# A change to a kernel

A Trainium2 kernel in raw Bass. Each change is traced through the code before it is run; then its result is given, and at the end why.

## The inputs

From the reference program:

~~~python
D_MODEL = 1024
BATCH = 1
SEQ = 256
DEPTH = 1
N_BRANCH = 4
BRANCH_W = D_MODEL // 4
POOL_WINDOWS = (2, 4, 8, 16)
POOL_GROUPS = len(POOL_WINDOWS)
POOL_GW = BRANCH_W // POOL_GROUPS
SG_HEADS = 4
SG_CHUNK = 128
SG_HD = BRANCH_W // SG_HEADS
CONV_WIDTH = 31
ATT_HEADS = 4
ATT_HD = BRANCH_W // ATT_HEADS
ATT_BLOCK = 128
COL_SIZES = (
    BRANCH_W,
    2 * BRANCH_W,
    2 * BRANCH_W,
    BRANCH_W,
    BRANCH_W,
    BRANCH_W,
    ATT_HEADS,
    N_BRANCH * D_MODEL,
)
COL_TOTAL = int(sum(COL_SIZES))
COL_SPLITS = tuple(int(i) for i in np.cumsum(COL_SIZES)[:-1])
N_EXPERTS = 64
TOP_K = 6
N_GROUPS = 8
TOPK_GROUPS = 4
EXPERT_FF = 256
SHARED_FF = 256
ROUTE_SCALE = 2.5
MOE_CHUNK = 128
EPS = 1e-6
N_MOD = 6
kernel_name = "hybrid_pool_sgmlp_conformer_fox_moe_adaln"
_drawn_inputs = setup_inputs
def setup_inputs(seed: int = 0) -> dict:
    key = jax.random.key(seed)
    ks = jax.random.split(key, 32)
    f32 = jnp.float32
    n = lambda i, shape: jax.random.normal(ks[i], shape, dtype=f32)
    L, D, E = DEPTH, D_MODEL, N_EXPERTS
    return {
        "x": n(0, (BATCH, SEQ, D)),
        "c": n(1, (BATCH, D)),
        "w_in": n(2, (L, D, COL_TOTAL)) * D ** -0.5,
        "b_f": 3.0 + 0.5 * n(3, (L, ATT_HEADS)),
        "pool_w": n(4, (L, POOL_GROUPS, POOL_GW, POOL_GW)) * POOL_GW ** -0.5,
        "pool_scale": 1.0 + 0.1 * n(5, (L, BRANCH_W)),
        "sg_ln_g": 1.0 + 0.1 * n(6, (L, BRANCH_W)),
        "sg_ln_b": 0.02 * n(7, (L, BRANCH_W)),
        "sg_w": n(8, (L, SG_HEADS, SG_CHUNK, SG_CHUNK)) * (0.5 * SG_CHUNK ** -0.5),
        "sg_b": 1.0 + 0.1 * n(9, (L, SG_HEADS, SG_CHUNK)),
        "conv_w": n(10, (L, CONV_WIDTH, BRANCH_W)) * CONV_WIDTH ** -0.5,
        "conv_b": 0.02 * n(11, (L, BRANCH_W)),
        "conv_ln_g": 1.0 + 0.1 * n(12, (L, BRANCH_W)),
        "conv_ln_b": 0.02 * n(13, (L, BRANCH_W)),
        "w_branch": n(14, (L, N_BRANCH, BRANCH_W, D)) * BRANCH_W ** -0.5,
        "w_out": n(15, (L, D, D)) * D ** -0.5,
        "mix_norm_g": 1.0 + 0.1 * n(16, (L, D)),
        "ffn_norm_g": 1.0 + 0.1 * n(17, (L, D)),
        "ada_w": n(18, (L, D, N_MOD * D)) * (0.5 * D ** -0.5),
        "ada_b": 0.02 * n(19, (L, N_MOD * D)),
        "router_w": n(20, (L, D, E)) * D ** -0.5,
        "router_bias": 0.01 * n(21, (L, E)),
        "exp_w1": n(22, (L, E, D, EXPERT_FF)) * D ** -0.5,
        "exp_w3": n(23, (L, E, D, EXPERT_FF)) * D ** -0.5,
        "exp_w2": n(24, (L, E, EXPERT_FF, D)) * EXPERT_FF ** -0.5,
        "shared_w1": n(25, (L, D, SHARED_FF)) * D ** -0.5,
        "shared_w3": n(26, (L, D, SHARED_FF)) * D ** -0.5,
        "shared_w2": n(27, (L, SHARED_FF, D)) * SHARED_FF ** -0.5,
        "final_norm_g": 1.0 + 0.1 * n(28, (D,)),
    }
def setup_inputs(seed=0):
    import zlib
    import numpy as np
    out = dict(_drawn_inputs(seed))
    spreads = {}
    factors = {'sg_ln_g': 3.095, 'sg_ln_b': 26.535, 'conv_b': 3.527, 'conv_ln_b': 3.761}
    for name, (base, spread) in spreads.items():
        noise = np.random.default_rng([zlib.crc32(name.encode()), seed]).standard_normal(out[name].shape)
        drawn = base * np.exp(spread * noise) if base else spread * noise
        out[name] = __import__('jax').numpy.asarray(drawn.astype(out[name].dtype))
    for name, factor in factors.items():
        out[name] = (out[name] * factor).astype(out[name].dtype)
    return out
~~~

## The kernel

This version passes the check below. Parts that the changes do not touch are left out, as marked.

~~~python
from contextlib import ExitStack
import concourse.bass as bass
from concourse import mybir
F32 = mybir.dt.float32
I32 = mybir.dt.int32
BF16 = mybir.dt.bfloat16
ALU = mybir.AluOpType
ACT = mybir.ActivationFunctionType
AX = mybir.AxisListType.X
P = 128
D = 1024
T = 256
TB = T // P
KD = D // P
BW = 256
NB = 4
HEADS = 4
HD = BW // HEADS
TAPS = 31
E = 64
TOPK = 6
GROUPS = 8
TOPG = 4
ROUTE_SCALE = 2.5
FF = 256
CAP = 64
PAIRS = E // 2
MAX_PASS = T // CAP
EPS = 1e-6
NEG = -1e30
COL = {"pool": 0, "sg_u": 256, "sg_v": 512, "conv_a": 768, "conv_g": 1024, "q": 1280, "k": 1536,
       "v": 1792, "f": 2048, "gate": 2052}
RING_PAIRS = 2
SLOTS = 6 * RING_PAIRS
UNIT = 2048
MIX = ["conv_g", "conv_a", "q", "k", "v", "sg_v", "sg_u", "pool"]
CONV_AT = 4
LAG = 3
N_GATE = 16
def unit_plan():
    units = [("ada", i) for i in range(8)] + [("mix", i) for i in range(8)]
    for g in range(N_GATE):
        if g % 4 == 3:
            units.append(("branch", g // 4))
        units += [("gate", g), ("ada", 8 + g)]
    units += [("out", i) for i in range(4)] + [("sw1", 0), ("sw3", 0), ("sw2", 0)]
    return units
UNITS = unit_plan()
SLOT = {u: i % SLOTS for i, u in enumerate(UNITS)}
BEFORE = {u: UNITS[i - SLOTS] for i, u in enumerate(UNITS) if i >= SLOTS}
FILLS = {u: i // SLOTS for i, u in enumerate(UNITS)}
CONST = {"ident": 128, "rows4": 128, "bias_sel": 24 * 32, "upper": 128, "strict": 128, "ones": 256,
         "mask": 384, "inv": 512, "iota": 64, "thr": 3}
C_AT, C_W = {}, 0
# ... lines 55 to 57 left out
C_EARLY = C_AT["upper"]
PARAM = {"c": 8, "mix_g": 8, "pool_scale": 2, "conv_b": 2, "conv_g": 2, "conv_beta": 2,
         "conv_w": 2 * TAPS, "b_f": 1}
P_AT, P_W = {}, 0
# ... lines 62 to 64 left out
MISC = {"wf": KD * HEADS, "sg_w": HEADS * P, "pool_w": 2 * P, "sg_g": BW, "sg_beta": BW, "sg_bias": 2 * T}
M_AT, M_W = {}, 0
# ... lines 67 to 69 left out
OUT_BANK = [6, 7, 4, 5]
def decoder_layer(nc, a, out):
    with ExitStack() as ctx:
        def sb(name, shape, dt=F32):
            return ctx.enter_context(nc.sbuf_tensor(name, shape, dt))
        def sem(name):
            return ctx.enter_context(nc.semaphore(name))
        def carver(region, size):
            at = [0]
            def carve(*shape, parts=P):
                n = 1
                for d in shape:
                    n *= d
                flat = region[0:parts, at[0]:at[0] + n]
                at[0] += n
                assert at[0] <= size, (at[0], size)
                if len(shape) == 1:
                    return flat
                names = "abcd"[:len(shape)]
                pattern = "p (" + " ".join(names) + ") -> p " + " ".join(names)
                return flat.rearrange(pattern, **{x: d for x, d in zip(names, shape)})
            return carve
# ... lines 92 to 114 left out
        wsum = sb("wsum", [P, TB])
# ... lines 116 to 119 left out
        def mi(name, pattern, **kw):
            return misc[:, M_AT[name]:M_AT[name] + MISC[name]].rearrange(pattern, **kw)
# ... lines 122 to 127 left out
        PAD = TAPS - 1
        PP = 16
        KA = HD + 2
# ... lines 131 to 150 left out
        c5 = carver(reg5, W5)
# ... lines 152 to 154 left out
        c6 = carver(reg6, W6)
# ... lines 156 to 167 left out
        fz = sig[0:HEADS, 3:5, :].rearrange("p a t -> p (a t)")[:, 0:3 * T].rearrange("p (r t) -> p r t", r=3)
        c6 = carver(reg6, W6)
        c6(NB * 2 * T + 2 * T)
        take = c6(TB * P).bitcast(BF16).rearrange("p (b t s) -> p b t s", b=2, t=TB)
        gtake = c6(2, TB, P)
        xg = c6(2, KD, P)
        turned = c6(2, 4, P)
        y_sb = c6(D)
        c5 = carver(reg5, W5)
        sg1, th, hid = c5(FF), c5(FF), c5(FF)
        c6 = carver(reg6, NB * 2 * T)
        score, sel, gt = c6(TB, E), c6(TB, E), c6(TB, E)
        eq, pre, picked = c6(TB, E), c6(TB, E), c6(TB, E)
        top = c6(TB, GROUPS, 8)
        gs, gt_g, eq_g, pre_g = (c6(TB, GROUPS) for _ in range(4))
        EP = E + 4
        pos = c6(TB, EP)
        gates = c6(TB, EP)
        hid_s = c6(TB, FF)
        hT_flat = hT[:, :, :].rearrange("p k t -> p (k t)")
        parts = [r.bitcast(BF16).rearrange("p (b d) -> p b d", b=TB)
                 for r in (reg3[:, 0:D], reg4[:, D:2 * D], hT_flat[:, 0:D])]
        hidT_s = hT_flat[:, D:D + 2 * T].rearrange("p (b j t) -> p b j t", b=TB, j=2)
        bank = [ctx.enter_context(nc.psum_tensor(f"bank{i}", [P, 512], F32)) for i in range(8)]
        B_UNIT = [0, 1]
        B_ADA, B_CAST = 2, 3
        B_OUT = [0, 1, 2, 3]
        B_GATH, B_HID, B_Y = 4, 5, [6, 7]
# ... lines 196 to 199 left out
        w2_used = [sem(f"w2_used{r}") for r in range(RING_PAIRS)]
        names = """x_in const_in par_in ada_b_in misc_in late_in v_step a_step p_step
# ... lines 202 to 207 left out
            gb_done merged_done branch_done part2_done cast_done cast_read out_mm
            x2_done x2_sq x2_var x2_rstd h2_done h2T_done h2T_read
            part_done rest_done sc_mm score_done picked_done rank_done npass_done sh_done sh_sig sh_hid sh_T sh_TT
            take_raw take_built gathered gath_read sig1_done th_done hid_done turn_done turn_read
            y0_done y_read pos_next sum_done x3_done x3_sq x3_var x3_rstd fin_done stored""".split()
        S = {n: sem(n) for n in names}
        unit_read = [sem(f"unit_read{b}") for b in range(2)]
        def cn(name, lo=0, hi=None):
            at = C_AT[name]
            return const[:, at + lo:at + (CONST[name] if hi is None else hi)]
        def pr(name, lo=0, hi=None):
            at = P_AT[name]
            return par[:, at + lo:at + (PARAM[name] if hi is None else hi)]
        ident = cn("ident")
        def unit(u):
            return ring[:, SLOT[u], :]
        def linker(eng, s):
            count = [0]
            def link(ins):
                count[0] += 1
                ins.then_inc(s, 1)
                eng.wait_ge(s, count[0])
            return link
        def source(u):
# ... lines 232 to 244 left out
        def used_up(u):
            kind, i = u
            return {"ada": (S["ada_done"], i + 1), "mix": (S["unit_done"], i + 1), "gate": (S["unit_done"], 9 + i),
                    "branch": (S["branch_done"], 4 * i + 4), "out": (S["out_mm"], 4)}[kind]
# ... lines 249 to 294 left out
            def fill(t, value, count):
                pool.memset(t, value).then_inc(S["zero_done"], 1)
                pool.wait_ge(S["zero_done"], count)
# ... lines 298 to 315 left out
        def _(act):
# ... lines 317 to 323 left out
            for tb in range(TB):
                link(act.activation(junk[:, :], x_sb[:, tb, :], ACT.Square, accum_out=ssq[:, tb:tb + 1]))
            act.activation(ssq[:, 2:4], ssq[:, 0:2], ACT.Copy, scale=1.0 / D).then_inc(S["x_sq"], 1)
            act.wait_ge(S["x_var"], 1)
            act.activation(rstd[:, 2:4], rstd[:, 0:2], ACT.Sqrt).then_inc(S["x_rstd"], 1)
# ... lines 329 to 334 left out
            for k in range(4, KD):
                act.activation(hT[:, k, :], bank[4 + k // 2][:, (k % 2) * 256:(k % 2 + 1) * 256], ACT.Identity,
                               bias=s_c[:, k:k + 1], scale=a_c[:, k:k + 1]).then_inc(S["h_done"], 1)
            def read_unit(i):
                act.wait_ge(S["unit_done"], i + 1)
            def ub(i):
                return bank[B_UNIT[i % 2]]
            read_unit(0)
            act.activation(sig_c[:, :, :].rearrange("p j t -> p (j t)"), ub(0)[:, :], ACT.Sigmoid)\
               .then_inc(unit_read[0], 1)
            act.wait_ge(S["f_read"], 2)
            link(act.activation(fz[:, 2, :], fz[:, 1, :], ACT.Exp, scale=-1.0))
            act.activation(fz[:, 1, :], fz[:, 2, :], ACT.Ln, bias=1.0).then_inc(S["exp_f"], 1)
            read_unit(2)
            act.wait_ge(S["zero_done"], 6)
            for h in range(HEADS):
                lo = 64 * (h % 2)
                ins = act.activation(qa[0:HD, h, :], ub(2)[lo:lo + HD, (h // 2) * T:(h // 2 + 1) * T], ACT.Copy,
                                     scale=HD ** -0.5)
                ins.then_inc(unit_read[0] if h == HEADS - 1 else S["q_done"], 1)
            read_unit(3)
            for h in range(HEADS):
                lo = 64 * (h % 2)
                ins = act.activation(ka[0:HD, h, :], ub(3)[lo:lo + HD, (h // 2) * T:(h // 2 + 1) * T], ACT.Copy)
                ins.then_inc(unit_read[1] if h == HEADS - 1 else S["k_done"], 1)
            act.wait_ge(S["cum_done"], 2)
            act.dma_start(qa[HD:HD + 1, :, :], fz[:, 0:1, :]).then_inc(S["cum_rows"], 16)
            act.dma_start(ka[HD + 1:HD + 2, :, :], fz[:, 1:2, :]).then_inc(S["cum_rows"], 16)
            read_unit(4)
            act.activation(v_sb[:, :, :].rearrange("p b c -> p (b c)"), ub(4)[:, :], ACT.Copy)\
               .then_inc(unit_read[0], 1)
            def exps(h):
                act.wait_ge(S["logit_done"], 3 * (h + 1))
                for qb in range(2):
                    lo, n = (0, P) if qb == 0 else (P, T)
                    act.activation(prob[:, h, lo:lo + n], logit[:, h % 2, lo:lo + n], ACT.Exp,
                                   bias=nmax[:, h, qb:qb + 1], accum_out=psum_p[:, h, qb:qb + 1])\
                       .then_inc(S["exp_done"], 1)
            def probs_turned(h):
                act.wait_ge(S["pT_done"], h + 1)
                act.activation(probT[:, h, :], bank[4 + h][:, 0:384], ACT.Copy).then_inc(S["pT_read"], 1)
# ... lines 376 to 400 left out
            def cast_out(m):
                act.wait_ge(S["cast_done"], m + 1)
                if m == 0:
                    act.wait_ge(S["sg_y"], 1)
                which, cols = m // 2, slice((m % 2) * 512, (m % 2 + 1) * 512)
                if which != 2:
                    act.activation([gate_m, shift_f, None, gate_f][which][:, cols], bank[B_CAST][:, :], ACT.Copy)\
                       .then_inc(S["cast_read"], 1)
# ... lines 409 to 441 left out
            def h_part(i):
                act.activation(parts[i], h2, ACT.Copy).then_inc(S["part_done"], 1)
# ... lines 444 to 463 left out
            with act.Fori(0, passes) as ps:
                with act.Fori(0, PAIRS // RING_PAIRS) as it:
                    for r in range(RING_PAIRS):
# ... lines 467 to 469 left out
                        def copy_gathered(q):
                            act.wait_ge(S["gathered"], 2 * n + (3 + q))
                            act.activation(xg[:, nxt, 4 * q:4 * q + 4, :].rearrange("p k s -> p (k s)"),
                                           bank[B_GATH][:, :], ACT.Copy).then_inc(S["gath_read"], 1)
                        copy_gathered(0)
                        act.wait_ge(w13_used[r], use + 2)
                        act.activation(sg1[:, :], bank[B_HID][:, 0:FF], ACT.Sigmoid).then_inc(S["sig1_done"], 1)
                        copy_gathered(1)
                        act.wait_ge(S["turn_done"], n + 1)
                        act.activation(turned[:, r, :, :].rearrange("p k s -> p (k s)"), bank[B_HID][:, :], ACT.Copy)\
                           .then_inc(S["turn_read"], 1)
            for tb in range(TB):
                for k in (2 * tb, 2 * tb + 1):
                    cols = slice((k % 2) * 512, (k % 2 + 1) * 512)
                    act.wait_ge(S["x3_done"], k + 1)
                    act.activation(junk[:, cols], x_sb[:, tb, cols], ACT.Square, accum_out=ssq[:, k:k + 1])\
                       .then_inc(S["x3_sq"], 1)
                act.wait_ge(S["x3_var"], tb + 1)
                act.activation(rstd[:, 10 + tb:11 + tb], rstd[:, 8 + tb:9 + tb], ACT.Sqrt).then_inc(S["x3_rstd"], 1)
        @block.vector
        def _(dve):
            link = linker(dve, S["v_step"])
            dve.wait_ge(S["x_sq"], 1)
            link(dve.tensor_scalar(rstd[:, 0:2], ssq[:, 2:4], EPS, None, ALU.add))
            dve.reciprocal(rstd[:, 0:2], rstd[:, 0:2]).then_inc(S["x_var"], 1)
            dve.wait_ge(S["c_sig"], 1)
            link(dve.tensor_tensor(cact[:, :], csig[:, :], pr("c"), ALU.mult))
            dve.tensor_copy(crep[:, :, :], cact[:, :].unsqueeze(2).to_broadcast([P, KD, 32])).then_inc(S["c_rep"], 1)
            dve.wait_ge(S["x_rstd"], 1)
            for tb in range(TB):
# ... lines 500 to 543 left out
            def mask_and_max(h):
                dve.wait_ge(S["logits_done"], h + 1)
                if h >= 2:
                    dve.wait_ge(S["exp_done"], 2 * (h - 1))
                dve.tensor_tensor(logit[:, h % 2, :], bank[4 + h][:, 0:384], cn("mask"), ALU.add)\
                   .then_inc(S["logit_done"], 1)
                dve.wait_ge(S["logit_done"], 3 * h + 1)
                for qb in range(2):
                    lo, n = (0, P) if qb == 0 else (P, T)
                    dve.tensor_reduce(nmax[:, h, qb:qb + 1], logit[:, h % 2, lo:lo + n], AX, ALU.max, negate=True)\
                       .then_inc(S["logit_done"], 1)
            def normalise(h):
                dve.wait_ge(S["exp_done"], 2 * (h + 1))
                link(dve.reciprocal(rden[:, h, :], psum_p[:, h, :]))
                for qb in range(2):
                    lo, n = (0, P) if qb == 0 else (P, T)
                    dve.tensor_scalar(prob[:, h, lo:lo + n], prob[:, h, lo:lo + n], rden[:, h, qb:qb + 1], None, ALU.mult)\
                       .then_inc(S["prob_done"], 1)
# ... lines 562 to 569 left out
            def gelu_inner(t, z):
                link(dve.tensor_tensor(t, z, z, ALU.mult))
                link(dve.tensor_scalar(t, t, 1.5957691216057308 * 0.044715, 1.5957691216057308, ALU.mult, ALU.add))
                return dve.tensor_tensor(t, t, z, ALU.mult)
# ... lines 574 to 611 left out
            def conv_norm_1():
                dve.wait_ge(S["csum_done"], 1)
                link(dve.tensor_scalar(mean_c[:, :], bank[7][:, 0:T], 1.0 / BW, None, ALU.mult))
                for j in range(2):
                    link(dve.tensor_tensor(conv[:, j, :], conv[:, j, :], mean_c[:, :], ALU.subtract))
                dve.tensor_tensor(sq_c[:, :, :], conv[:, :, :], conv[:, :, :], ALU.mult).then_inc(S["conv_c"], 1)
            def conv_norm_2():
                dve.wait_ge(S["cvar_done"], 1)
                link(dve.tensor_scalar(rs_c[:, :], bank[6][:, 0:T], 1.0 / BW, EPS, ALU.mult, ALU.add))
                dve.reciprocal(rs_c[:, :], rs_c[:, :]).then_inc(S["conv_var"], 1)
            def merge(g):
                dc, n = g // 4, g % 4
                dve.wait_ge(S["branch_done"], g + 1)
                dst = merged[:, 2 * dc:2 * dc + 2, :].rearrange("p k t -> p (k t)")
                o = dst if n == 0 else gb[:, :]
                if n and 3 * dc + n > 1:
                    dve.wait_ge(S["merged_done"], 3 * dc + n - 1)
                dve.tensor_tensor(o, bank[4 + g % 2][:, :], sig[:, g % (LAG + 2), :], ALU.mult).then_inc(S["gb_done"], 1)
                if n:
                    dve.wait_ge(S["gb_done"], g + 1)
                    dve.tensor_tensor(dst, dst, gb[:, :], ALU.add).then_inc(S["merged_done"], 1)
            def scale_rows(hf):
                cols = slice(hf * 512, (hf + 1) * 512)
                dve.wait_ge(S["cast_done"], 5 + hf)
                dve.wait_ge(S["late_in"], 48)
                dve.scalar_tensor_tensor(out=scale_f[:, cols], in0=bank[B_CAST][:, :], scalar=1.0, in1=scale_f[:, cols],
                                         op0=ALU.add, op1=ALU.mult).then_inc(S["cast_read"], 1)
# ... lines 639 to 672 left out
            def pick(vals, n, k, m_gt, m_eq, m_pre):
                for tb in range(TB):
                    link(dve.max(top8[:, tb, :], vals[:, tb, :]))
                kth = top8[:, :, k - 1:k].to_broadcast([P, TB, n])
                link(dve.tensor_tensor(m_gt, vals, kth, ALU.is_gt))
                link(dve.tensor_tensor(m_eq, vals, kth, ALU.is_equal))
                link(dve.tensor_reduce(need[:, :], m_gt, AX, ALU.add))
                link(dve.tensor_scalar(need[:, :], need[:, :], -1.0, float(k), ALU.mult, ALU.add))
                for tb in range(TB):
                    link(dve.tensor_tensor_scan(m_pre[:, tb, :], cn("ones", 0, n), m_eq[:, tb, :], 0.0, ALU.mult, ALU.add))
                link(dve.tensor_tensor(m_pre, m_pre, need[:, :].unsqueeze(2).to_broadcast([P, TB, n]), ALU.is_le))
                link(dve.tensor_tensor(m_eq, m_eq, m_pre, ALU.mult))
                return dve.tensor_tensor(m_gt, m_gt, m_eq, ALU.add)
# ... lines 686 to 694 left out
            link(dve.tensor_tensor(sel[:, :, :].rearrange("p b (g i) -> p (b g) i", g=GROUPS),
                                   sel[:, :, :].rearrange("p b (g i) -> p (b g) i", g=GROUPS),
                                   gt_g[:, :, :].rearrange("p b g -> p (b g)").unsqueeze(2).to_broadcast([P, TB * GROUPS, 8]),
                                   ALU.add))
            pick(sel[:, :, :], E, TOPK, picked[:, :, :], eq[:, :, :], pre[:, :, :]).then_inc(S["picked_done"], 1)
            dve.wait_ge(S["picked_done"], 1)
            link(dve.tensor_tensor(gt[:, :, :], score[:, :, :], picked[:, :, :], ALU.mult))
            link(dve.tensor_reduce(wsum[:, :], gt[:, :, :], AX, ALU.add))
            link(dve.reciprocal(wsum[:, :], wsum[:, :]))
            link(dve.tensor_scalar(wsum[:, :], wsum[:, :], ROUTE_SCALE, None, ALU.mult))
            link(dve.tensor_tensor(gates[:, :, 0:E], gt[:, :, :], wsum[:, :].unsqueeze(2).to_broadcast([P, TB, E]), ALU.mult))
            link(dve.tensor_copy(gates[:, :, E:EP], gates[:, :, 0:4]))
            dve.wait_ge(S["rank_done"], 1)
            link(dve.scalar_tensor_tensor(out=pos[:, :, 0:E], in0=bank[4][:, 0:TB * E].rearrange("p (b e) -> p b e", b=TB),
                                          scalar=1.0, in1=picked[:, :, :], op0=ALU.add, op1=ALU.mult))
# ... lines 710 to 713 left out
            link(dve.tensor_reduce(most[:, :], over[:, :], AX, ALU.add))
            dve.tensor_scalar(n_pass[:, :], most[:, :], 1.0, None, ALU.add).then_inc(S["npass_done"], 1)
            iota = cn("iota").unsqueeze(1).to_broadcast([P, 2, CAP])
            def build(b, first, dyn, count):
                for tb in range(TB):
                    sl = bass.ds(first, 2) if dyn else slice(first, first + 2)
                    pp = pos[:, tb, sl].unsqueeze(2).to_broadcast([P, 2, CAP])
                    dve.tensor_tensor(take[:, b, tb, :].rearrange("p (e s) -> p e s", e=2), iota, pp, ALU.is_equal)\
                       .then_inc(S["take_raw"], 1)
                for tb in range(TB):
                    sl = bass.ds(first, 2) if dyn else slice(first, first + 2)
                    gg = gates[:, tb, sl].unsqueeze(2).to_broadcast([P, 2, CAP])
                    dve.wait_ge(S["take_raw"], count * 2 + (tb + 1))
                    dve.tensor_tensor(gtake[:, b, tb, :].rearrange("p (e s) -> p e s", e=2),
                                      take[:, b, tb, :].rearrange("p (e s) -> p e s", e=2), gg, ALU.mult)\
                       .then_inc(S["take_built"], 1)
            build(0, 0, False, 0)
            build(1, 2, False, 1)
            for tb in range(TB):
                dve.wait_ge(S["sh_sig"], tb + 1)
                link(dve.tensor_tensor(hid_s[:, tb, :], hid_s[:, tb, :], bank[5 + tb][:, 0:FF], ALU.mult))
                dve.tensor_tensor(hid_s[:, tb, :], hid_s[:, tb, :], bank[5 + tb][:, FF:2 * FF], ALU.mult)\
                   .then_inc(S["sh_hid"], 1)
            link(dve.memset(turned[:, 1, 2:4, :], 0.0))
            dve.memset(y_sb[:, :], 0.0).then_inc(S["y_read"], 2)
            passes = dve.value_load(n_pass[0:1, 0:1], min_val=1, max_val=MAX_PASS)
            with dve.Fori(0, passes) as ps:
                with dve.Fori(0, PAIRS // RING_PAIRS) as it:
                    for r in range(RING_PAIRS):
                        use = ps * (PAIRS // RING_PAIRS) + it
                        n = use * RING_PAIRS + r
                        dve.wait_ge(S["sig1_done"], n + 1)
                        dve.tensor_tensor(th[:, :], sg1[:, :], bank[B_HID][:, 0:FF], ALU.mult).then_inc(S["th_done"], 1)
                        dve.wait_ge(S["th_done"], n + 1)
                        dve.tensor_tensor(hid[:, :], th[:, :], bank[B_HID][:, FF:2 * FF], ALU.mult)\
                           .then_inc(S["hid_done"], 1)
                        dve.wait_ge(S["turn_done"], n + 1)
                        build(r, it * (2 * RING_PAIRS) + (2 * r + 4), True, n + 2)
                        dve.wait_ge(S["y0_done"], n + 1)
                        dve.tensor_copy(y_sb[:, 0:512], bank[B_Y[0]][:, :]).then_inc(S["y_read"], 1)
                        dve.wait_ge(w2_used[r], use + 2)
                        dve.tensor_copy(y_sb[:, 512:D], bank[B_Y[1]][:, :]).then_inc(S["y_read"], 1)
                dve.wait_ge(S["take_built"], (ps + 1) * (2 * PAIRS) + 4)
                dve.tensor_scalar(pos[:, :, :], pos[:, :, :], -float(CAP), None, ALU.add).then_inc(S["pos_next"], 1)
                dve.wait_ge(S["pos_next"], ps + 1)
            dve.wait_ge(S["final_in"], 16)
            for tb in range(TB):
                for k in (2 * tb, 2 * tb + 1):
                    cols = slice((k % 2) * 512, (k % 2 + 1) * 512)
                    dve.wait_ge(S["sum_done"], k + 1)
                    if k == 0:
                        dve.wait_ge(S["cast_read"], 8)
                    if k:
                        dve.wait_ge(S["x3_done"], k)
                    link(dve.tensor_tensor(gb[:, :], bank[B_OUT[k]][:, :], gate_f[:, cols], ALU.mult))
                    dve.tensor_tensor(x_sb[:, tb, cols], x_sb[:, tb, cols], gb[:, :], ALU.add).then_inc(S["x3_done"], 1)
                dve.wait_ge(S["x3_sq"], 2 * tb + 2)
                link(dve.tensor_tensor(rstd[:, 8 + tb:9 + tb], ssq[:, 2 * tb:1 + 2 * tb], ssq[:, 1 + 2 * tb:2 + 2 * tb], ALU.add))
                link(dve.tensor_scalar(rstd[:, 8 + tb:9 + tb], rstd[:, 8 + tb:9 + tb], 1.0 / D, EPS, ALU.mult, ALU.add))
                dve.reciprocal(rstd[:, 8 + tb:9 + tb], rstd[:, 8 + tb:9 + tb]).then_inc(S["x3_var"], 1)
                dve.wait_ge(S["x3_rstd"], tb + 1)
                for hf in range(2):
# ... lines 776 to 779 left out
        def _(pe):
            def mm(o, lhsT, rhs, start=True, stop=True):
                return pe.matmul(o, lhsT, rhs, start=start, stop=stop, skip_group_check=True)
            def ready(u):
                pe.wait_ge(landed[SLOT[u]], 16 * (FILLS[u] + 1))
            pe.wait_ge(S["const_in"], 16)
            def ada(i, b):
                u = ("ada", i)
                ready(u)
                w = unit(u).rearrange("p (k n) -> p k n", k=KD)
                cols = slice((i % 2) * 256, (i % 2 + 1) * 256)
                for k in range(KD):
                    q = 32 * (k % 4)
                    mm(bank[b][q:q + 32, cols], crep[:, k, :], w[:, k, :], start=k < 4, stop=k >= 5)
                sel_row = cn("bias_sel", i * 32, (i + 1) * 32)
                mm(bank[b][0:32, cols], sel_row, ada_b[:, :], start=False, stop=True).then_inc(S["ada_done"], 1)
# ... lines 796 to 812 left out
            def begin_unit(i, u):
                ready(u)
                if i >= 2:
                    pe.wait_ge(unit_read[i % 2], i // 2)
                return bank[B_UNIT[i % 2]], unit(u).rearrange("p (k n) -> p k n", k=KD)
            def channels(i, u):
                b, w = begin_unit(i, u)
                for m in range(2):
                    for k in range(KD):
                        ins = mm(b[:, m * T:(m + 1) * T], w[:, k, m * P:(m + 1) * P], hT[:, k, :], k == 0, k == KD - 1)
                ins.then_inc(S["unit_done"], 1)
            def tokens(i, u):
                b, w = begin_unit(i, u)
                for tb in range(TB):
                    for k in range(KD):
                        ins = mm(b[:, tb * BW:(tb + 1) * BW], hT[:, k, tb * P:(tb + 1) * P], w[:, k, :], k == 0, k == KD - 1)
                ins.then_inc(S["unit_done"], 1)
            def logits(h):
                b = bank[4 + h]
                mm(b[:, 0:P], qa[:, h, 0:P], ka[:, h, 0:P])
                mm(b[:, P:P + T], qa[:, h, P:T], ka[:, h, :]).then_inc(S["logits_done"], 1)
            def turn_probs(h):
                pe.wait_ge(S["prob_done"], 2 * h + 2)
                for q in range(3):
                    ins = pe.transpose(bank[4 + h][:, q * P:(q + 1) * P], prob[:, h, q * P:(q + 1) * P], ident)
                ins.then_inc(S["pT_done"], 1)
            pe.wait_ge(S["h_done"], 8)
            channels(0, ("mix", 0))
            channels(1, ("mix", 1))
            pe.wait_ge(S["misc_in"], 32)
            for k in range(KD):
                ins = mm(bank[7][0:HEADS, 0:T], wf[:, k, :], hT[:, k, :], k == 0, k == KD - 1)
            ins.then_inc(S["f_done"], 1)
            channels(2, ("mix", 2))
            channels(3, ("mix", 3))
            tokens(4, ("mix", 4))
            pe.wait_ge(unit_read[0], 2)
# ... lines 850 to 860 left out
            def attend():
                pe.wait_ge(unit_read[0], 3)
                for h in range(HEADS):
                    pe.wait_ge(S["pT_read"], HEADS if h == 0 else h + 1)
                    lo, c = 64 * (h % 2), (h // 2) * T
                    vh = slice(h * HD, (h + 1) * HD)
                    mm(bank[4][lo:lo + HD, c:c + P], v_sb[:, 0, vh], probT[:, h, 0:P])
                    mm(bank[4][lo:lo + HD, c + P:c + T], v_sb[:, 0, vh], probT[:, h, P:T], True, False)
                    ins = mm(bank[4][lo:lo + HD, c + P:c + T], v_sb[:, 1, vh], probT[:, h, T:T + P], False, True)
                ins.then_inc(S["av_done"], 1)
            def spatial():
                pe.wait_ge(S["vn_done"], TB)
                pe.wait_ge(S["sgw_done"], HEADS)
                for h in range(HEADS):
                    lo, c = 64 * (h % 2), (h // 2) * T
                    for tb in range(TB):
                        ins = mm(bank[5][lo:lo + HD, c + tb * P:c + (tb + 1) * P], zv[:, tb, h * HD:(h + 1) * HD],
                                 sgw[:, h, :])
                ins.then_inc(S["sg_done"], 1)
            def pool_linear():
                pe.wait_ge(S["pooled_done"], 1)
                for j in range(2):
                    ins = mm(bank[6][:, j * T:(j + 1) * T], pool_w[:, j, :], pooled[:, j, :])
                ins.then_inc(S["pool_mm"], 1)
            def channel_sum(b, src, done):
                for j in range(2):
                    ins = mm(b[:, 0:T], cn("ones", 0, P), src[:, j, :], j == 0, j == 1)
                ins.then_inc(done, 1)
            def cast(m):
                pe.wait_ge(S["part2_done"], m + 1)
                if m:
                    pe.wait_ge(S["cast_read"], m)
                mm(bank[B_CAST][:, :], cn("rows4"), part2[:, m % 2, :]).then_inc(S["cast_done"], 1)
# ... lines 894 to 981 left out
            def gather(b, q):
                for k in range(4):
                    for tb in range(TB):
                        for i in range(3):
                            ins = mm(bank[B_GATH][:, k * P:(k + 1) * P], parts[i][:, tb, 4 * q + k::KD],
                                     take[:, b, tb, :], tb == 0 and i == 0, tb == 1 and i == 2)
                ins.then_inc(S["gathered"], 1)
# ... lines 989 to 991 left out
            gather(0, 0)
            pe.wait_ge(S["gath_read"], 1)
            gather(0, 1)
            pe.wait_ge(S["sh_hid"], TB)
# ... lines 996 to 1001 left out
            for k in range(4):
                tb, hf = k // 2, k % 2
                for j in range(2):
                    ins = mm(bank[B_OUT[k]][:, :], hidT_s[:, tb, j, :],
                             unit(("sw2", 0))[:, j * D + hf * 512:j * D + (hf + 1) * 512], j == 0, False)
            ins.then_inc(w2_used[1], 1)
            def scatter(b, k, stop=False):
                tb, hf = k // 2, k % 2
                return mm(bank[B_OUT[k]][:, :], turned[:, b, 2 + tb, :], y_sb[:, hf * 512:(hf + 1) * 512], False, stop)
            passes = pe.value_load(n_pass[0:1, 0:1], min_val=1, max_val=MAX_PASS)
            with pe.Fori(0, passes) as ps:
                with pe.Fori(0, PAIRS // RING_PAIRS) as it:
                    for r in range(RING_PAIRS):
                        use = ps * (PAIRS // RING_PAIRS) + it
                        n = use * RING_PAIRS + r
                        nxt = (r + 1) % 2
                        pe.wait_ge(S["take_built"], 2 * n + 4)
                        pe.wait_ge(S["gath_read"], 2 * n + 2)
                        gather(nxt, 0)
                        pe.wait_ge(w13_landed[r], (use + 1) * 64)
                        w13 = ring[:, 6 * r:6 * r + 4, :].rearrange("p (e w) (k f) -> p e w k f", e=2, k=KD)
                        for k in range(KD):
                            for e in range(2):
                                q = CAP * e
                                ins = mm(bank[B_HID][q:q + CAP, :].rearrange("p (w f) -> p w f", w=2),
                                         xg[:, r, k, q:q + CAP], w13[:, e, :, k, :], k == 0, k == KD - 1)
                        ins.then_inc(w13_used[r], 1)
                        pe.wait_ge(S["gath_read"], 2 * n + 3)
                        gather(nxt, 1)
                        pe.wait_ge(S["y_read"], 2 * n + 2)
                        scatter(nxt, 0)
                        scatter(nxt, 1)
                        pe.wait_ge(S["hid_done"], n + 1)
                        for j in range(2):
                            pe.transpose(bank[B_HID][:, j * P:(j + 1) * P], hid[:, j::2], ident)
                        for tb in range(TB):
                            ins = pe.transpose(bank[B_HID][:, (2 + tb) * P:(3 + tb) * P], gtake[:, r, tb, :], ident)
                        ins.then_inc(S["turn_done"], 1)
                        scatter(nxt, 2)
                        scatter(nxt, 3)
                        pe.wait_ge(S["turn_read"], n + 1)
                        pe.wait_ge(w2_landed[r], (use + 1) * 32)
                        for hf in range(2):
                            for j in range(2):
                                for e in range(2):
                                    q = CAP * e
                                    ins = mm(bank[B_Y[hf]][q:q + CAP, :], turned[:, r, j, q:q + CAP],
                                             ring[:, 6 * r + 4 + e, j * D + hf * 512:j * D + (hf + 1) * 512], j == 0, j == 1)
                            ins.then_inc(w2_used[r] if hf else S["y0_done"], 1)
            last = passes * (2 * PAIRS)
            pe.wait_ge(S["y_read"], last + 2)
            for k in range(4):
                scatter(1, k, True).then_inc(S["sum_done"], 1)
def constants():
    import numpy as np
    c = {n: np.zeros((P, w), np.float32) for n, w in CONST.items()}
    i, j = np.arange(P)[:, None], np.arange(P)[None, :]
    c["ident"][:] = i == j
    c["upper"][:] = i <= j
    c["strict"][:] = i < j
    c["ones"][:] = 1
    c["rows4"][0::32] = 1
    causal = np.where(j <= i, 0, NEG).astype(np.float32)
    c["mask"][:, 0:P] = causal
    c["mask"][:, 2 * P:3 * P] = causal
    t = np.arange(T) + 1
    for g in range(4):
        c["inv"][64 * (g % 2):64 * (g % 2) + 64, (g // 2) * T:(g // 2 + 1) * T] = 1.0 / np.minimum(t, 2 ** (g + 1))
    c["iota"][:] = np.arange(CAP)
    c["thr"][:] = [CAP, 2 * CAP, 3 * CAP]
    for u in range(24):
        c["bias_sel"][u, 32 * u:32 * u + 32] = 1
    return np.concatenate([c[n] for n in CONST], 1)
def lay_out(inp):
    import numpy as np
    cols = [inp["c"][0].reshape(P, KD), inp["mix_norm_g"][0].reshape(P, KD)]
# ... lines 1078 to 1095 left out
_INS = ["x", "w_in", "w_branch", "w_out", "ffn_norm_g", "ada_w", "router_w", "router_bias", "exp_w1", "exp_w3", "exp_w2",
        "shared_w1", "shared_w3", "shared_w2", "final_norm_g"]
def kernel(**inputs):
# ... lines 1099 to 1108 left out
    aps = {n[:-5]: nc.dram_tensor(n, v.shape, mybir.dt.from_np(v.dtype), kind="ExternalInput").ap()
           for n, v in arrays.items()}
    out = nc.dram_tensor("out_dram", (1, T, D), F32, kind="ExternalOutput").ap()
# ... lines 1112 to 1115 left out
~~~

## The check

Each version is built for the chip and then run in the instruction-level simulator with its race detector on. The run must end, and the outputs must be finite and agree with the reference within bounds. A version can fail by a data race, a semaphore race, a deadlock, NaN or inf, wrong values, a read of memory that it has not written, or a refusal by the build. The simulator fills memory that was never written with NaN and refuses most reads of bytes that still belong to an earlier tile. The race detector takes semaphore waits and drains, with what follows from them, as order. Queue order serves between TensorE's matmuls and transposes, except in the row-tile case below; on another engine it does not order a compute instruction's write after an earlier compute instruction's read, whatever the distance. It also counts as data races, when nothing orders them, two engines on one PSUM bank and 32-partition quadrant, reads included; two matmuls from different row tiles of one tiling mode into one bank and quadrant; and two Pool instructions in which different Q7 cores both read or both write the same 16 partitions, the cores being counted from each operand's start partition. A wait on an engine's compute instruction covers its earlier compute instructions. Most reads of SBUF or PSUM bytes last written under another tensor's name are refused, padding included.

## Change 1, to the kernel above

~~~diff
--- before.py
+++ after.py
@@ -169,20 +169,27 @@
         c6 = carver(reg6, W6)
         c6(NB * 2 * T + 2 * T)
         take = c6(TB * P).bitcast(BF16).rearrange("p (b t s) -> p b t s", b=2, t=TB)
-        gtake = c6(2, TB, P)
         xg = c6(2, KD, P)
-        turned = c6(2, 4, P)
-        y_sb = c6(D)
+        turned = c6(2, 2, P)
+        give = c6(TB * P).bitcast(BF16).rearrange("p (b t s) -> p b t s", b=2, t=TB)
+        y_parts = c6(3 * D // 2).bitcast(BF16).rearrange("p (i d) -> p i d", i=3)
+        y_rest = [c6(512)]
+        ident_b = c6(P // 2).bitcast(BF16)
+        EP = E + 4
+        gate_parts = c6(TB * 3 * EP // 2).bitcast(BF16).rearrange("p (t i e) -> p t i e", t=TB, i=3)
+        gate_pair = c6(2 * TB * 3).bitcast(BF16).rearrange("p (b t i e) -> p b t i e", b=2, t=TB, i=3)
+        slot_gate = c6(2)
         c5 = carver(reg5, W5)
         sg1, th, hid = c5(FF), c5(FF), c5(FF)
+        y_rest.append(c5(512))
         c6 = carver(reg6, NB * 2 * T)
         score, sel, gt = c6(TB, E), c6(TB, E), c6(TB, E)
         eq, pre, picked = c6(TB, E), c6(TB, E), c6(TB, E)
         top = c6(TB, GROUPS, 8)
         gs, gt_g, eq_g, pre_g = (c6(TB, GROUPS) for _ in range(4))
-        EP = E + 4
         pos = c6(TB, EP)
         gates = c6(TB, EP)
+        gates_rest = c6(TB, EP)
         hid_s = c6(TB, FF)
         hT_flat = hT[:, :, :].rearrange("p k t -> p (k t)")
         parts = [r.bitcast(BF16).rearrange("p (b d) -> p b d", b=TB)
@@ -208,8 +215,8 @@
             gb_done merged_done branch_done part2_done cast_done cast_read out_mm
             x2_done x2_sq x2_var x2_rstd h2_done h2T_done h2T_read
             part_done rest_done sc_mm score_done picked_done rank_done npass_done sh_done sh_sig sh_hid sh_T sh_TT
-            take_raw take_built gathered gath_read sig1_done th_done hid_done turn_done turn_read
-            y0_done y_read pos_next sum_done x3_done x3_sq x3_var x3_rstd fin_done stored""".split()
+            take_built pair_gates gate_mm slot_gated gathered gath_read sig1_done th_done hid_done turn_done turn_read
+            give_mm give_read y0_done y_top y_less_top y_mid y_split pos_next sum_done ident_b_done x3_done x3_sq x3_var x3_rstd fin_done stored""".split()
         S = {n: sem(n) for n in names}
         unit_read = [sem(f"unit_read{b}") for b in range(2)]
         def cn(name, lo=0, hi=None):
@@ -342,9 +349,6 @@
             read_unit(0)
             act.activation(sig_c[:, :, :].rearrange("p j t -> p (j t)"), ub(0)[:, :], ACT.Sigmoid)\
                .then_inc(unit_read[0], 1)
-            act.wait_ge(S["f_read"], 2)
-            link(act.activation(fz[:, 2, :], fz[:, 1, :], ACT.Exp, scale=-1.0))
-            act.activation(fz[:, 1, :], fz[:, 2, :], ACT.Ln, bias=1.0).then_inc(S["exp_f"], 1)
             read_unit(2)
             act.wait_ge(S["zero_done"], 6)
             for h in range(HEADS):
@@ -352,6 +356,9 @@
                 ins = act.activation(qa[0:HD, h, :], ub(2)[lo:lo + HD, (h // 2) * T:(h // 2 + 1) * T], ACT.Copy,
                                      scale=HD ** -0.5)
                 ins.then_inc(unit_read[0] if h == HEADS - 1 else S["q_done"], 1)
+            act.wait_ge(S["f_read"], 2)
+            link(act.activation(fz[:, 2, :], fz[:, 1, :], ACT.Exp, scale=-1.0))
+            act.activation(fz[:, 1, :], fz[:, 2, :], ACT.Ln, bias=1.0).then_inc(S["exp_f"], 1)
             read_unit(3)
             for h in range(HEADS):
                 lo = 64 * (h % 2)
@@ -476,8 +483,16 @@
                         act.activation(sg1[:, :], bank[B_HID][:, 0:FF], ACT.Sigmoid).then_inc(S["sig1_done"], 1)
                         copy_gathered(1)
                         act.wait_ge(S["turn_done"], n + 1)
-                        act.activation(turned[:, r, :, :].rearrange("p k s -> p (k s)"), bank[B_HID][:, :], ACT.Copy)\
+                        act.activation(turned[:, r, :, :].rearrange("p k s -> p (k s)"), bank[B_HID][:, 0:2 * P], ACT.Copy)\
                            .then_inc(S["turn_read"], 1)
+                        act.wait_ge(S["y0_done"], n + 1)
+                        act.activation(y_parts[:, 0, 0:512], bank[B_Y[0]][:, :], ACT.Copy).then_inc(S["y_top"], 1)
+                        act.wait_ge(w2_used[r], use + 2)
+                        act.activation(y_parts[:, 0, 512:D], bank[B_Y[1]][:, :], ACT.Copy).then_inc(S["y_top"], 1)
+                        for hf in range(2):
+                            act.wait_ge(S["y_less_top"], 2 * n + (hf + 1))
+                            act.activation(y_parts[:, 1, hf * 512:(hf + 1) * 512], y_rest[hf], ACT.Copy)\
+                               .then_inc(S["y_mid"], 1)
             for tb in range(TB):
                 for k in (2 * tb, 2 * tb + 1):
                     cols = slice((k % 2) * 512, (k % 2 + 1) * 512)
@@ -698,12 +713,7 @@
                                    ALU.add))
             pick(sel[:, :, :], E, TOPK, picked[:, :, :], eq[:, :, :], pre[:, :, :]).then_inc(S["picked_done"], 1)
             dve.wait_ge(S["picked_done"], 1)
-            link(dve.tensor_tensor(gt[:, :, :], score[:, :, :], picked[:, :, :], ALU.mult))
-            link(dve.tensor_reduce(wsum[:, :], gt[:, :, :], AX, ALU.add))
-            link(dve.reciprocal(wsum[:, :], wsum[:, :]))
-            link(dve.tensor_scalar(wsum[:, :], wsum[:, :], ROUTE_SCALE, None, ALU.mult))
-            link(dve.tensor_tensor(gates[:, :, 0:E], gt[:, :, :], wsum[:, :].unsqueeze(2).to_broadcast([P, TB, E]), ALU.mult))
-            link(dve.tensor_copy(gates[:, :, E:EP], gates[:, :, 0:4]))
+            dve.tensor_copy(ident_b, ident).then_inc(S["ident_b_done"], 1)
             dve.wait_ge(S["rank_done"], 1)
             link(dve.scalar_tensor_tensor(out=pos[:, :, 0:E], in0=bank[4][:, 0:TB * E].rearrange("p (b e) -> p b e", b=TB),
                                           scalar=1.0, in1=picked[:, :, :], op0=ALU.add, op1=ALU.mult))
@@ -714,28 +724,37 @@
             link(dve.tensor_reduce(most[:, :], over[:, :], AX, ALU.add))
             dve.tensor_scalar(n_pass[:, :], most[:, :], 1.0, None, ALU.add).then_inc(S["npass_done"], 1)
             iota = cn("iota").unsqueeze(1).to_broadcast([P, 2, CAP])
-            def build(b, first, dyn, count):
+            def build(b, first, dyn):
                 for tb in range(TB):
                     sl = bass.ds(first, 2) if dyn else slice(first, first + 2)
                     pp = pos[:, tb, sl].unsqueeze(2).to_broadcast([P, 2, CAP])
                     dve.tensor_tensor(take[:, b, tb, :].rearrange("p (e s) -> p e s", e=2), iota, pp, ALU.is_equal)\
-                       .then_inc(S["take_raw"], 1)
-                for tb in range(TB):
-                    sl = bass.ds(first, 2) if dyn else slice(first, first + 2)
-                    gg = gates[:, tb, sl].unsqueeze(2).to_broadcast([P, 2, CAP])
-                    dve.wait_ge(S["take_raw"], count * 2 + (tb + 1))
-                    dve.tensor_tensor(gtake[:, b, tb, :].rearrange("p (e s) -> p e s", e=2),
-                                      take[:, b, tb, :].rearrange("p (e s) -> p e s", e=2), gg, ALU.mult)\
                        .then_inc(S["take_built"], 1)
-            build(0, 0, False, 0)
-            build(1, 2, False, 1)
+            def pair_gates(b, first, dyn):
+                sl = bass.ds(first, 2) if dyn else slice(first, first + 2)
+                dve.tensor_copy(gate_pair[:, b, :, :, :].rearrange("p t i e -> p (t i) e"),
+                                gate_parts[:, :, :, sl].rearrange("p t i e -> p (t i) e")).then_inc(S["pair_gates"], 1)
+            build(0, 0, False)
+            build(1, 2, False)
+            link(dve.tensor_tensor(gt[:, :, :], score[:, :, :], picked[:, :, :], ALU.mult))
+            link(dve.tensor_reduce(wsum[:, :], gt[:, :, :], AX, ALU.add))
+            link(dve.reciprocal(wsum[:, :], wsum[:, :]))
+            link(dve.tensor_scalar(wsum[:, :], wsum[:, :], ROUTE_SCALE, None, ALU.mult))
+            link(dve.tensor_tensor(gates[:, :, 0:E], gt[:, :, :], wsum[:, :].unsqueeze(2).to_broadcast([P, TB, E]), ALU.mult))
+            link(dve.tensor_copy(gates[:, :, E:EP], gates[:, :, 0:4]))
+            link(dve.tensor_copy(gate_parts[:, :, 0, :], gates[:, :, :]))
+            link(dve.tensor_tensor(gates_rest[:, :, :], gates[:, :, :], gate_parts[:, :, 0, :], ALU.subtract))
+            link(dve.tensor_copy(gate_parts[:, :, 1, :], gates_rest[:, :, :]))
+            link(dve.tensor_tensor(gate_parts[:, :, 2, :], gates_rest[:, :, :], gate_parts[:, :, 1, :], ALU.subtract))
+            pair_gates(0, 0, False)
+            pair_gates(1, 2, False)
             for tb in range(TB):
                 dve.wait_ge(S["sh_sig"], tb + 1)
                 link(dve.tensor_tensor(hid_s[:, tb, :], hid_s[:, tb, :], bank[5 + tb][:, 0:FF], ALU.mult))
                 dve.tensor_tensor(hid_s[:, tb, :], hid_s[:, tb, :], bank[5 + tb][:, FF:2 * FF], ALU.mult)\
                    .then_inc(S["sh_hid"], 1)
-            link(dve.memset(turned[:, 1, 2:4, :], 0.0))
-            dve.memset(y_sb[:, :], 0.0).then_inc(S["y_read"], 2)
+            dve.memset(give[:, 1, :, :], 0.0).then_inc(S["give_read"], 1)
+            dve.memset(y_parts[:, :, :], 0.0).then_inc(S["y_split"], 2)
             passes = dve.value_load(n_pass[0:1, 0:1], min_val=1, max_val=MAX_PASS)
             with dve.Fori(0, passes) as ps:
                 with dve.Fori(0, PAIRS // RING_PAIRS) as it:
@@ -745,14 +764,27 @@
                         dve.wait_ge(S["sig1_done"], n + 1)
                         dve.tensor_tensor(th[:, :], sg1[:, :], bank[B_HID][:, 0:FF], ALU.mult).then_inc(S["th_done"], 1)
                         dve.wait_ge(S["th_done"], n + 1)
-                        dve.tensor_tensor(hid[:, :], th[:, :], bank[B_HID][:, FF:2 * FF], ALU.mult)\
+                        dve.wait_ge(S["gate_mm"], n + 1)
+                        dve.tensor_copy(slot_gate[:, r:r + 1], bank[B_Y[0]][:, 0:1]).then_inc(S["slot_gated"], 1)
+                        dve.wait_ge(S["slot_gated"], n + 1)
+                        dve.scalar_tensor_tensor(out=hid[:, :], in0=th[:, :], scalar=slot_gate[:, r:r + 1],
+                                                 in1=bank[B_HID][:, FF:2 * FF], op0=ALU.mult, op1=ALU.mult)\
                            .then_inc(S["hid_done"], 1)
-                        dve.wait_ge(S["turn_done"], n + 1)
-                        build(r, it * (2 * RING_PAIRS) + (2 * r + 4), True, n + 2)
-                        dve.wait_ge(S["y0_done"], n + 1)
-                        dve.tensor_copy(y_sb[:, 0:512], bank[B_Y[0]][:, :]).then_inc(S["y_read"], 1)
-                        dve.wait_ge(w2_used[r], use + 2)
-                        dve.tensor_copy(y_sb[:, 512:D], bank[B_Y[1]][:, :]).then_inc(S["y_read"], 1)
+                        dve.wait_ge(S["give_mm"], n + 1)
+                        dve.tensor_copy(give[:, r, :, :].rearrange("p t s -> p (t s)"), bank[B_HID][:, 2 * P:4 * P])\
+                           .then_inc(S["give_read"], 1)
+                        build(r, it * (2 * RING_PAIRS) + (2 * r + 4), True)
+                        pair_gates(r, it * (2 * RING_PAIRS) + (2 * r + 4), True)
+                        for hf in range(2):
+                            cols = slice(hf * 512, (hf + 1) * 512)
+                            dve.wait_ge(S["y_top"], 2 * n + (hf + 1))
+                            dve.tensor_tensor(y_rest[hf], bank[B_Y[hf]][:, :], y_parts[:, 0, cols], ALU.subtract)\
+                               .then_inc(S["y_less_top"], 1)
+                        for hf in range(2):
+                            cols = slice(hf * 512, (hf + 1) * 512)
+                            dve.wait_ge(S["y_mid"], 2 * n + (hf + 1))
+                            dve.tensor_tensor(y_parts[:, 2, cols], y_rest[hf], y_parts[:, 1, cols], ALU.subtract)\
+                               .then_inc(S["y_split"], 1)
                 dve.wait_ge(S["take_built"], (ps + 1) * (2 * PAIRS) + 4)
                 dve.tensor_scalar(pos[:, :, :], pos[:, :, :], -float(CAP), None, ALU.add).then_inc(S["pos_next"], 1)
                 dve.wait_ge(S["pos_next"], ps + 1)
@@ -839,11 +871,11 @@
             pe.wait_ge(S["h_done"], 8)
             channels(0, ("mix", 0))
             channels(1, ("mix", 1))
+            channels(2, ("mix", 2))
             pe.wait_ge(S["misc_in"], 32)
             for k in range(KD):
                 ins = mm(bank[7][0:HEADS, 0:T], wf[:, k, :], hT[:, k, :], k == 0, k == KD - 1)
             ins.then_inc(S["f_done"], 1)
-            channels(2, ("mix", 2))
             channels(3, ("mix", 3))
             tokens(4, ("mix", 4))
             pe.wait_ge(unit_read[0], 2)
@@ -1007,7 +1039,11 @@
             ins.then_inc(w2_used[1], 1)
             def scatter(b, k, stop=False):
                 tb, hf = k // 2, k % 2
-                return mm(bank[B_OUT[k]][:, :], turned[:, b, 2 + tb, :], y_sb[:, hf * 512:(hf + 1) * 512], False, stop)
+                for i in range(3):
+                    ins = mm(bank[B_OUT[k]][:, :], give[:, b, tb, :], y_parts[:, i, hf * 512:(hf + 1) * 512],
+                             False, stop and i == 2)
+                return ins
+            pe.wait_ge(S["ident_b_done"], 1)
             passes = pe.value_load(n_pass[0:1, 0:1], min_val=1, max_val=MAX_PASS)
             with pe.Fori(0, passes) as ps:
                 with pe.Fori(0, PAIRS // RING_PAIRS) as it:
@@ -1019,6 +1055,7 @@
                         pe.wait_ge(S["gath_read"], 2 * n + 2)
                         gather(nxt, 0)
                         pe.wait_ge(w13_landed[r], (use + 1) * 64)
+                        pe.wait_ge(S["give_read"], n + 1)
                         w13 = ring[:, 6 * r:6 * r + 4, :].rearrange("p (e w) (k f) -> p e w k f", e=2, k=KD)
                         for k in range(KD):
                             for e in range(2):
@@ -1026,17 +1063,26 @@
                                 ins = mm(bank[B_HID][q:q + CAP, :].rearrange("p (w f) -> p w f", w=2),
                                          xg[:, r, k, q:q + CAP], w13[:, e, :, k, :], k == 0, k == KD - 1)
                         ins.then_inc(w13_used[r], 1)
+                        pe.wait_ge(S["y_split"], 2 * n + 2)
+                        pe.wait_ge(S["pair_gates"], n + 1)
+                        for e in range(2):
+                            q = CAP * e
+                            for tb in range(TB):
+                                for i in range(3):
+                                    ins = mm(bank[B_Y[0]][q:q + CAP, 0:1], take[:, r, tb, q:q + CAP],
+                                             gate_pair[:, r, tb, i, e:e + 1], tb == 0 and i == 0, tb == 1 and i == 2)
+                        ins.then_inc(S["gate_mm"], 1)
                         pe.wait_ge(S["gath_read"], 2 * n + 3)
                         gather(nxt, 1)
-                        pe.wait_ge(S["y_read"], 2 * n + 2)
                         scatter(nxt, 0)
                         scatter(nxt, 1)
                         pe.wait_ge(S["hid_done"], n + 1)
                         for j in range(2):
-                            pe.transpose(bank[B_HID][:, j * P:(j + 1) * P], hid[:, j::2], ident)
+                            ins = pe.transpose(bank[B_HID][:, j * P:(j + 1) * P], hid[:, j::2], ident)
+                        ins.then_inc(S["turn_done"], 1)
                         for tb in range(TB):
-                            ins = pe.transpose(bank[B_HID][:, (2 + tb) * P:(3 + tb) * P], gtake[:, r, tb, :], ident)
-                        ins.then_inc(S["turn_done"], 1)
+                            ins = mm(bank[B_HID][:, (2 + tb) * P:(3 + tb) * P], take[:, r, tb, :], ident_b)
+                        ins.then_inc(S["give_mm"], 1)
                         scatter(nxt, 2)
                         scatter(nxt, 3)
                         pe.wait_ge(S["turn_read"], n + 1)
@@ -1049,7 +1095,7 @@
                                              ring[:, 6 * r + 4 + e, j * D + hf * 512:j * D + (hf + 1) * 512], j == 0, j == 1)
                             ins.then_inc(w2_used[r] if hf else S["y0_done"], 1)
             last = passes * (2 * PAIRS)
-            pe.wait_ge(S["y_read"], last + 2)
+            pe.wait_ge(S["y_split"], last + 2)
             for k in range(4):
                 scatter(1, k, True).then_inc(S["sum_done"], 1)
 def constants():
~~~

### Trace

1. The hunks, in order.
- Carving: `gtake` and `y_sb` go. `turned` shrinks to (2, 2, P). New in reg6: `give`, `y_parts`, `y_rest[0]`, `ident_b`, `gate_parts`, `gate_pair`, `slot_gate`, `gates_rest`. `y_rest[1]` is in reg5.
- Semaphores: `take_raw` and `y_read` go. `pair_gates`, `gate_mm`, `slot_gated`, `give_mm`, `give_read`, `y_top`, `y_less_top`, `y_mid`, `y_split`, `ident_b_done` come.
- ACT: the Exp/Ln on `fz` moves behind the `qa` copies.
- ACT loop: the `turned` copy reads `bank[B_HID][:, 0:2 * P]`. New copies go from banks 6 and 7 and from `y_rest` into `y_parts`.
- DVE: `ident_b` copy. The gate arithmetic moves after `build`. `build` increments `take_built` directly. `pair_gates` is new.
- DVE: memsets of `give[:, 1]` and `y_parts`.
- DVE loop: `slot_gate` comes from bank 6 column 0, `hid` is a scalar_tensor_tensor, `give` comes from `bank[B_HID][:, 2 * P:4 * P]`, and y is split.
- PE: `channels(2, ...)` moves before the `wf` matmuls.
- PE: `scatter` issues three bf16 matmuls. Gate matmuls write bank 6. `turn_done` and `give_mm` become separate signals. The last wait is on `y_split`.

2. Space in reg6, in fp32 words after the skipped 2560.
- Before: 256 + 512 + 2048 + 1024 + 1024 = 4864.
- After: take 256, xg 2048, turned 512, give 256, y_parts 1536, y_rest 512, ident_b 64, gate_parts 2·3·68/2 = 204, gate_pair 12, slot_gate 2, which sums to 5402.
- The growth is 538 words. `W6` and `W5` are in left-out lines, so these two bounds cannot be tested.
- The second carver has the printed bound 2048: 768 + 128 + 64 + 136 + 136 + 136 + 512 = 1880, which fits.
- `gate_pair` is 12 words, or 24 bf16, and 2·2·3·2 = 24 matches. `give` is 512 bf16 = 2·2·128.

3. Can the reordering at the start deadlock? `channels(2)` runs `begin_unit(2)`, which waits for `unit_read[0] >= 1`. ACT gives that with the Sigmoid after `read_unit(0)`, which needs only unit 0. ACT then waits for unit 2 (now issued before the f matmuls), and for `f_read >= 2` after it. PE issues `f_done` straight after unit 2, waiting only on `misc_in`. `channels(3)` needs `unit_read[1] >= 1`, whose first increment is left out, as is the DVE order around `f_read`. The printed lines form no cycle.

4. Operand legality. The new matmuls pair bf16 with bf16: `take` with `gate_pair`, `take` with `ident_b`, `give` with `y_parts`. The `hid` instruction has one PSUM tensor input and an SBUF pointer scalar. The `y_rest` subtraction has one PSUM input. All new PSUM writes are fp32 matmul outputs. `ident_b` is written once by DVE, and `pe.wait_ge(S["ident_b_done"], 1)` precedes its first read.

5. Counts on trip n = 0 (r = 0, nxt = 1).
- PE waits for `take_built >= 4`. The two prologue builds give 2 each.
- `give_read >= 1` comes from the memset. `y_split >= 2` comes from the other memset. `pair_gates >= 1` comes from the prologue, which gives 2.
- On trip n, DVE raises `give_read` to n + 2, `y_split` to 2n + 4, `take_built` to 2n + 6 and `pair_gates` to n + 3. PE on trip n + 1 waits for n + 2, 2n + 4, 2n + 6 and n + 2.
- For n = 31 with one pass, `y_split` ends at 66 = `last + 2`. The counts close.

6. Bank 6. The gate matmuls write column 0 after `y_split >= 2n + 2`. That count follows DVE's read of bank 6 on trip n − 1, which itself waited on `y_top` and so on ACT's read. DVE's `slot_gate` copy waits on `gate_mm`. The w2 matmuls overwrite bank 6 after `hid_done >= n + 1`, which follows `slot_gated`. ACT reads bank 6 after `y0_done`, and DVE reads it only after `y_top >= 2n + 1`. ACT reads bank 7 after `w2_used[r] >= use + 2`, and DVE reads it after `y_top >= 2n + 2`. Each access to these two banks has its wait.

7. `take[:, r]` and `gate_pair[:, r]` are rewritten by DVE after `give_mm >= n + 1`. That increment sits on the last matmul reading `take[:, r]`, and matmuls complete in program order, so the gate matmuls are covered too. `give[:, r]` was last read by the scatters of trip n − 1, which also precede `give_mm`. `y_parts[:, 0, 0:512]` is rewritten after `y0_done`, behind scatters 0 to 3 of trip n.

8. Bank 5 (`B_HID`), PE against ACT. The PE lines on trip 0 are:
- two transposes into columns 0:256, with `ins.then_inc(S["turn_done"], 1)`;
- at once, `mm(bank[B_HID][:, (2 + tb) * P:(3 + tb) * P], take[:, r, tb, :], ident_b)` into columns 256:512, all 128 partitions, with `give_mm` on the last.

ACT does `act.wait_ge(S["turn_done"], n + 1)` and then reads `bank[B_HID][:, 0:2 * P]`. Before the change `turn_done` sat on the last of all four writes. Now two writes follow it. Does ACT wait for them? Its preceding wait is `gathered >= 2n + 4`, from `gather(nxt, 1)`, issued before the transposes. ACT never waits on `give_mm`. Does PE hold the give matmuls until ACT has read? `pe.wait_ge(S["turn_read"], n + 1)` stands after them and after `scatter(nxt, 3)`. So the ACT read and the two PE writes are unordered on bank 5 in all four quadrants. The Trainium skill, page "PSUM — Partial Sum Buffer", states that two engines on one bank and quadrant collide even at disjoint columns, and the check counts that as a data race.

9. Bank 5, DVE against ACT. DVE waits for `give_mm >= n + 1` and reads `bank[B_HID][:, 2 * P:4 * P]`. Its earlier waits on the trip are `sig1_done`, `th_done`, `gate_mm` and `slot_gated`. None follows `turn_read`, since `give_mm` fires before PE waits on it. ACT's `turned` copy does not wait on `give_read`. Two readers on one bank and quadrant without order make a second race, reads included by the check's terms.

10. Remaining places. `y_rest[hf]` is written by DVE after `y_top`, read by ACT after `y_less_top`, and rewritten on the next trip behind DVE's own `y_mid` wait. The w13 matmuls of trip n + 1 into bank 5 wait on `give_read >= n + 2` and follow `turn_read`. The gate parts are each linked before `pair_gates` reads them. Scaling `hid` by the slot's gate is the same product as the gated scatter, and three bf16 parts carry the fp32 value, so values should agree.

11. Weighing. The space bounds `W5` and `W6` cannot be formed and stay open as a build risk. The printed lines show no deadlock and no unwritten read. The missing order in step 8 exists on every schedule and is met on trip n = 0, with step 9 right behind it on the same bank. The run should stop with a PSUM bank conflict on bank 5.

Verdict before the run: it fails with a data race (chance of passing: 5 in 100).

### Result

The version failed with a data race.

~~~text
PsumBankConflict: PSUM bank conflict (core 0): Activation READ(bank5) and the earlier PE WRITE(bank5) both use PSUM bank 5, partitions 0-31, and nothing orders them: the earlier instruction is PE instruction #989 and engine Activation is only synchronized with PE instructions through #987.
Prior Instruction I-2506 :  PE Matmult out=[dt.float32@bank5_set+384:[[512, 128], [1, 128]]] in=[dt.bfloat16@reg6_set+15360:[[16568, 128], [1, 128]], dt.bfloat16@reg6_set+5248:[[16568, 128], [1, 128]]] start_tensor_calc=True stop_tensor_calc=True tile_size=(128, 128) tile_position=(0, 0)  update:S[give_mm]++1
Current Instruction I-519 : ACT Activation wait:S[turn_done]>=R[Activation_tmp_516] out=[dt.float32@reg6_set+4864:[[8284, 128], [1, 256]]] in=[dt.float32@bank5_set:[[512, 128], [1, 256]], 0, 1, 0] func=ActivationFunctionType.Copy  update:S[turn_read]++1
~~~

## Trying a fix

Step 8 found this fault. Activation's read of `bank5_set` waits for `turn_done` and is synchronized through PE #987; PE #989, the write at `bank5_set+384` that raises `give_mm`, follows. The `give` matmuls must come after `turn_read`; step 9's DVE read, behind `give_mm`, then also follows Activation's read.

~~~diff
--- before.py
+++ after.py
@@ -1081,10 +1081,10 @@
                             ins = pe.transpose(bank[B_HID][:, j * P:(j + 1) * P], hid[:, j::2], ident)
                         ins.then_inc(S["turn_done"], 1)
+                        scatter(nxt, 2)
+                        scatter(nxt, 3)
+                        pe.wait_ge(S["turn_read"], n + 1)
                         for tb in range(TB):
                             ins = mm(bank[B_HID][:, (2 + tb) * P:(3 + tb) * P], take[:, r, tb, :], ident_b)
                         ins.then_inc(S["give_mm"], 1)
-                        scatter(nxt, 2)
-                        scatter(nxt, 3)
-                        pe.wait_ge(S["turn_read"], n + 1)
                         pe.wait_ge(w2_landed[r], (use + 1) * 32)
                         for hf in range(2):
~~~

Bank 5 now passes in turn from the transposes to ACT, back to PE for the `give` matmuls, and then to DVE. The next w13 matmuls still wait on `give_read`. ACT needs only `turn_done` and `gathered` before `turn_read`, so no cycle appears, and every count stays the same. `take[:, r]` is still rewritten only after `give_mm`. What remains is a fault hidden behind this one, most likely where the new reg6 carvings reuse space from left-out lines. Chance of passing: 84 in 100.

The patched version passed the check.

The run passed, so it bears out the order of steps 8 and 9 in the simulator; the patched version was not run on a chip. The patch cures the fault and keeps both signals. It gives up the overlap of the `give` matmuls and DVE's `give` copy with ACT's copy. The forecast's "ACT needs only `turn_done` and `gathered`" is false: ACT also waits on `w13_used[r]` earlier in the trip. Its "must come after `turn_read`" is too strict: ACT could wait on `give_mm` instead, if DVE's `give` copy then waited on `turn_read`.

## Why change 1 failed

The deciding rule, from the check and from the Trainium skill page "PSUM — Partial Sum Buffer", is that two engines on one bank and quadrant need order even at disjoint columns, two readers included. Before the change one signal, on the last of all four PE writes, protected these lines, and ACT was the bank's only reader after it. A chip would be harmed if the accesses overlap (not run): that page reports `PSUM_COLLISION` and wrong data for colliding reads.

The trace in hindsight. Step 8 decided it, with the pair that the message names. Recounted, 4864, 5402, 538, 1880 and 66 hold. Steps 2 and 3 rested on left-out lines (`W5`, `W6`, the first `unit_read[1]` increment, the DVE order around `f_read`). The result settles both: the build accepted the carving, and the run reached the expert loop without deadlock. The race of step 9 was not reported, since the run stopped earlier; in the patched version `give_mm` follows `turn_read`, which orders DVE's copy after ACT's. Step 10's claim on values was argued, not computed; the patched version keeps that arithmetic and agrees with the reference within the check's bounds in the simulator.

To carry over. When a change adds matmuls into a PSUM bank or moves a `then_inc`, check each reader of that bank and quadrant, whatever the columns: what it waits on covers the last write, directly or through another engine, or the later writes are ordered after the reader. Check also that two engines reading that bank and quadrant are ordered with each other.
